# A change to a kernel

A Trainium2 kernel in raw Bass. Each change is traced through the code before it is run; then its result is given, and at the end why.

## The inputs

From the reference program:

~~~python
D_MODEL = 2048
BATCH = 1
SEQ = 256
DEPTH = 2
N_A_LAYERS = DEPTH // 2
N_B_LAYERS = DEPTH - N_A_LAYERS
RMS_EPS = 1e-6
L2_EPS = 1e-6
NEG_INF = -1e30
FORCE_SCORE = 1e4
GDN_QK_HEADS = 16
GDN_V_HEADS = 32
GDN_HEAD_DIM = 128
GDN_QK_DIM = GDN_QK_HEADS * GDN_HEAD_DIM
GDN_V_DIM = GDN_V_HEADS * GDN_HEAD_DIM
GDN_CONV_DIM = 2 * GDN_QK_DIM + GDN_V_DIM
GDN_CONV = 4
GDN_CHUNK = 64
GDN_IN_DIM = GDN_CONV_DIM + GDN_V_DIM + 2 * GDN_V_HEADS
NSA_HEADS = 16
NSA_KV_GROUPS = 4
NSA_HEADS_PER_GROUP = NSA_HEADS // NSA_KV_GROUPS
NSA_HEAD_DIM = 128
NSA_Q_DIM = NSA_HEADS * NSA_HEAD_DIM
NSA_IN_DIM = NSA_Q_DIM + 3 * NSA_HEADS
NSA_KV_DIM = 6 * NSA_KV_GROUPS * NSA_HEAD_DIM
CMP_BLOCK = 32
CMP_STRIDE = 16
CMP_HIDDEN = 256
SEL_BLOCK = 64
SEL_COUNT = 16
WINDOW = 512
Q_BLOCK = 128
SEL_RATIO = SEL_BLOCK // CMP_STRIDE
SEL_OVERLAP_W = (1.0, 2.0, 2.0, 2.0, 1.0)
FFN_HIDDEN = -(-8 * D_MODEL // (3 * 256)) * 256
kernel_name = "yoco_gdn_nsa_hybrid"
~~~

The reference program's inputs, by name, type and shape:

~~~text
x: float32 [1, 256, 2048]
mixer_norm_g: float32 [2, 2048]
ffn_norm_g: float32 [2, 2048]
ffn_w_gate_up: float32 [2, 2048, 11264]
ffn_w_down: float32 [2, 5632, 2048]
gdn_w_in: float32 [1, 2048, 12352]
gdn_conv_w: float32 [1, 4, 8192]
gdn_a_log: float32 [1, 32]
gdn_dt_bias: float32 [1, 32]
gdn_out_norm_g: float32 [1, 128]
gdn_w_out: float32 [1, 4096, 2048]
kv_norm_g: float32 [2048]
kv_w: float32 [2048, 3072]
cmp_pos: float32 [32, 128]
cmp_w1_k: float32 [4096, 256]
cmp_w2_k: float32 [256, 128]
cmp_w1_v: float32 [4096, 256]
cmp_w2_v: float32 [256, 128]
nsa_w_in: float32 [1, 2048, 2096]
nsa_w_out: float32 [1, 2048, 2048]
final_norm_g: float32 [2048]
~~~

## The kernel

This version passes the check below. Parts that the changes do not touch are left out, as marked.

~~~python
import concourse.bass as bass
from concourse import mybir
from contextlib import ExitStack
P = 128
SEQ, DM = 256, 2048
NT = SEQ // P
KT = DM // P
COLS = 512
CHK = 4
CHUNK = CHK * COLS
PIECE = CHUNK // 2
WS = 4
HEADS = 32
GROUPS = 8
FFN_H = 5632
FBLK = FFN_H // COLS
KVG = 4
CB = 15
CMPB = 32
EPS = 1e-6
RAWS = 4
LEVELS, QUADS = 6, 4
STEP_UPS = LEVELS + 1
C_GDN = 16 * GROUPS
C_FFN = 12 * FBLK
C_KV, C_CMP, C_ATT = 24, 8, 32
B_FFN0 = C_GDN
B_KV = B_FFN0 + C_FFN
B_CMP = B_KV + C_KV
B_ATT = B_CMP + C_CMP
B_FFN1 = B_ATT + C_ATT
CHUNKS = B_FFN1 + C_FFN
FFN_PIECE = {"11": 0, "21": 1, "13": 0, "24": 0, "pa": 2, "pb": 3}
FFN_ORDER = 4 * ["11 21 13 24 pa pb"]
FFN_OPS = [(kind, j, 4 * j + FFN_PIECE[kind]) for j in range(4) for kind in FFN_ORDER[j].split()] +     [("d", n, 16 + n) for n in range(8)]
# ... lines 36 to 41 stand in the diff
def surplus(o):
    return MORE * ((o >= O_KV - 8) + (o >= O_END - 8))
K_ID, K_TRI, K_ONE = [P * i for i in range(3)]
K_EPS = 3 * P
K_NH = K_EPS + 1
K_EARLY = 3 * P + 16
K_CAP, K_STRT, K_M1, K_M1T, K_LV = [K_EARLY + P * i for i in range(5)]
K_I32 = K_LV + QUADS * 32
K_C1 = K_I32 + 32
K_D1 = K_C1 + 32
K_D0 = K_D1 + P
K_CD = K_D1 + 2 * P
K_CV = K_CD + NT * CB
K_SL = K_CV + NT * CB
K_END = K_SL + 16
A_CONV, A_GAIN = 0, GROUPS * 32
A_ALOG = A_GAIN + 5 * KT
A_DT = A_ALOG + HEADS
A_ONG = A_DT + HEADS
A_POS = A_ONG + 1
A_END = A_POS + CMPB
GW = 36
AW = 28
PREP, SOLVE, OUT, ONCE = "prep", "solve", "out", "once"
# ... lines 66 to 74 left out
    if it not in GDN_PIECES:
# ... lines 76 to 86 left out
    for it in sorted(GDN_PIECES):
# ... lines 88 to 96 left out
def gdn_acc(it, part, n):
    return ACCS.get((it, part, n), 0) if isinstance(it, int) and it in GDN_PIECES else GDN_ACC.get(part, 0)
# ... lines 99 to 102 left out
def gdn_table(which, text):
    return sorted([(int(hs), name, GDN_PAIR.get(name), which) for hs, *names in (line.split() for line in
# ... lines 105 to 246 left out
def gdn_steps(it, hs):
    table = {0: FIRST_STEPS, 1: SOLVE_1 + PREP_1, LATE_Z: SOLVE_7 + PREP_7, GROUPS: LAST_STEPS,
             GROUPS + 1: []}.get(it) if isinstance(it, int) else None
# ... lines 250 to 252 left out
def att_run(part, g, lo=0, hi=8):
    return [(part, g, n) for n in range(lo, hi)]
# ... lines 255 to 263 left out
def att_table(text):
    return [(int(at), name, ATT_PAIR.get(name)) for at, *names in (line.split() for line in text.strip().split("\n"))
# ... lines 266 to 281 left out
def att_steps(it, at):
    table = {0: ATT_ONCE, KVG + 1: []}.get(it, ATT_CHAIN)
    return [(name, p, it if name == "q_t" or it == 0 else it - 1) for s, name, p in table
            if s == at and not (name == "q_t" and it == KVG)]
class Phase:
    def __init__(self, start, lists, lo=0, hi=0, body=()):
        self.start, self.lo, self.hi = dict(start), lo, hi
        self.per = {k: sum(q == k for q, _ in body) for k in start}
        self.base, self.index = {}, {}
        n = dict(start)
        its = sorted([i for i in lists if i < lo]) + (["body"] if hi > lo else []) + sorted(i for i in lists if i >= hi)
        for i in its:
            self.base[i] = dict(n)
# ... lines 295 to 299 left out
            times = hi - lo if i == "body" else 1
            n = {k: n[k] + times * seen[k] for k in n}
        self.end = n
    def before(self, name, it):
        key = it if isinstance(it, int) and it in self.base else "body"
        pair, at = self.index[key][name]
        value = self.base[key][pair] + at
        return value if key != "body" else (it - self.lo) * self.per[pair] + value
    def after(self, name, it):
        return self.before(name, it) + 1
def gdn_uses(it):
    uses, slots = [], gdn_slots(it)
    key = it if it in (0, 1, LATE_Z, GROUPS, GROUPS + 1) else None
    for hs in range(32):
        part, n = slots.get(hs, (None, 0))
# ... lines 315 to 318 left out
        uses += [(f"x{p}", m) for m, p, _ in gdn_steps(key, hs) if p is not None]
# ... lines 320 to 327 left out
    for at in range(16):
# ... lines 329 to 347 left out
FFN0 = Phase(NORM1.end, {0: ffn_uses(True, False), FBLK - 1: ffn_uses(True, True), FBLK: ffn_uses(False, True)}, 1, FBLK - 1,
# ... lines 349 to 355 left out
FFN1 = Phase(NORM4.end, {0: ffn_uses(True, False), FBLK - 1: ffn_uses(True, True), FBLK: ffn_uses(False, True)}, 1, FBLK - 1,
             ffn_uses(True, True))
class Chain:
    def __init__(self, eng, semaphore):
        self.eng, self.sem, self.n, self.seen = eng, semaphore, 0, 0
    def link(self, instruction):
        instruction.then_inc(self.sem, 1)
        self.n, self.seen = self.n + 1, self.seen + 1
        self.eng.wait_ge(self.sem, self.n)
    def loop(self, lo, hi, per, body):
        base = self.n
        with self.eng.Fori(lo, hi) as it:
            self.n, self.seen = (it - lo) * per + base, 0
            body(it)
            assert self.seen == per, (self.seen, per)
        self.n = base + (hi - lo) * per
def build(nc, stream, consts, params, tails, w2, gfin, x, xt, out):
    f32, f32r = mybir.dt.float32, mybir.dt.float32r
    ALU, ACT, AX = mybir.AluOpType, mybir.ActivationFunctionType, mybir.AxisListType
    MUL, ADD, SUB = ALU.mult, ALU.add, ALU.subtract
# ... lines 376 to 379 left out
    rows_dram = nc.dram_tensor("gdn_rows", (GROUPS, 1024), f32, kind="Internal").ap()
    def sb(name, shape, dt=f32):
        return ctx.enter_context(nc.sbuf_tensor(name, shape, dt))
    def sem(name):
        return ctx.enter_context(nc.semaphore(name))
    def psum(name):
        return ctx.enter_context(nc.psum_tensor(name, [P, NT * COLS], f32))
    with ctx:
        RAW = sb("RAW", [P, RAWS, PIECE])
        W_HI, W_LO = (sb(n, [P, WS, PIECE], f32r) for n in ("W_HI", "W_LO"))
        X_HI, X_LO = (sb(n, [P, KT * SEQ], f32r) for n in ("X_HI", "X_LO"))
# ... lines 391 to 400 left out
        def w(off, n):
            return WORK[:, off:off + n]
# ... lines 403 to 412 left out
            c = r if c is None else c
            return units(ap)[32 * r:32 * r + 32, :, 32 * c:32 * c + 32]
        def band(ap, r, n=32):
            return units(ap)[32 * r:32 * r + n, :, :]
        def odd(ap):
            return ap.rearrange("p u (a two n) -> p u a two n", two=2, n=32)[:, :, :, 1, :]
        def every(at, n=8):
            return K[:, at:at + P].unsqueeze(1).broadcast_to([P, n, P])
        ident, tri, ones = K[:, K_ID:K_ID + P], K[:, K_TRI:K_TRI + P], K[:, K_ONE:K_ONE + P]
        ong_col = PRM[:, A_ONG:A_ONG + 1]
        eps_col, minus_half = K[:, K_EPS:K_EPS + 1], K[:, K_NH:K_NH + 8]
        sumsq_c, rstd_c, rstd_q = SM[:, 0:2], SM[:, 2:4], SM[:, 4:6]
        osum_c, ors_c = SM[:, 8:16], SM[:, 16:24]
        tokraw = w(0, 1024)
        cin = WORK[:, 1024:1024 + 4 * 259].rearrange("p (b n) -> p b n", n=259)
        VN, QK1 = sb("VN", [P, 1024]), sb("QK1", [P, 512])
        vin = [VN[:, u * P:(u + 1) * P] for u in range(8)]
        cq, cv, qkn, vb, E, ES, N, AT, UF, zs = [w(2064 + 1024 * i, 1024) for i in range(10)]
        S, kd = w(2064 + 10240, 512), w(2064 + 10752, 512)
        tailraw = w(7 * 1024, 1024)
        XT = w(2064, KT * SEQ)
        junk = w(8 * 1024, DM)
        sg, hid = w(0, 1024), w(1024, 1024)
# ... lines 436 to 441 stand in the diff
        b0 = 4672
        tkv, kvT = [w(b0, 1024), w(b0 + 1024, 1024)], [w(b0 + 2048, 1024), w(b0 + 3072, 1024)]
        KV_TO = {0: kvT[0], 1: kvT[1], 2: kT[0], 4: kT[1]}
        XP, hc, hcT = w(b0 + 4096, 2048), w(b0 + 6144, 512), w(b0 + 6656, 256)
        w2s, tailraw2 = w(b0 + 7168, 512), w(b0 + 7680, KT * 64)
        qtok, qT, sm1_a, p1T, oacc, tmpo = [w(b0 + 1024 * i, 1024) for i in range(6)]
        sm0_a, p0T = w(b0 + 6144, 512), w(b0 + 6656, 512)
        sm1, sm0 = (sm1_a, VN[:, :]), (sm0_a, QK1[:, :])
        pcT = WORK[0:CB, b0 + 7168:b0 + 8192]
        scc, scb, small = w(b0 + 8192, 120), w(b0 + 8320, 120), w(b0 + 8448, 64)
        gsig = w(b0 + 8512, 96)
        hn = tiles2(w(8 * 1024, NT * DM))
        gfs = w(2 * 1024, DM)
        fin_junk, fin_parts = w(4 * 1024, NT * DM), SM[:, 8:16]
        (in_head, in_const, in_masks, sm_zero, x_first, tail_in, w2_in, fin_in, pad_zero, hi_ready, lo_ready, w_used, x_hi, sumsq, rstd, tail_hi, tail_lo,
         gate_abs, gate_exp, gate_ea, gate_ln, gate_g, gate_cum, gate_fac, rows_out, rows_in, conv_done, silu_done, sq_done, rb_done,
         qkn_done, qk1_done, cw_ready, gp_ready, dif_done, exp_done, n_ready, n_hi, n_strict, tu_fill, tu_ready, nc_done, nm_done, u_turned, u_ready, osq_done, osum_done,
         ors_done, o_scaled, act_hi, xp_done, xp_hi, xp_lo, mx_done, p_exp, sc_max, sc_exp, pc_ready,
         att_done, fin_mean, y_dve, y_act, out_done, dve_chain, pool_chain,
         t_done, m1_out, mix, silu_f, hid_done, z_step, z_hi, z_lo, act_lo) = (sem(n) for n in (
             "in_head in_const in_masks sm_zero x_first tail_in w2_in fin_in pad_zero hi_ready lo_ready w_used x_hi sumsq rstd tail_hi tail_lo "
             "gate_abs gate_exp gate_ea gate_ln gate_g gate_cum gate_fac rows_out rows_in conv_done silu_done sq_done rb_done "
             "qkn_done qk1_done cw_ready gp_ready dif_done exp_done n_ready n_hi n_strict tu_fill tu_ready nc_done nm_done u_turned u_ready osq_done osum_done "
             "ors_done o_scaled act_hi xp_done xp_hi xp_lo mx_done p_exp sc_max sc_exp pc_ready "
             "att_done fin_mean y_dve y_act out_done dve_chain pool_chain "
# ... lines 467 to 473 stand in the diff
        side_out = [sem(f"side_out{i}") for i in range(2)]
        def wait_past(eng, semaphore, n):
            if not (isinstance(n, int) and n == 0):
                eng.wait_ge(semaphore, n)
        def gdn_c(it):
            counts = {n: len(gdn_slots(n)) for n in range(GROUPS + 2)}
            return sum(counts[n] for n in range(it)) if isinstance(it, int) else it * 32 + (counts[0] + counts[1] - 64)
        def gdn_pieces(it):
            slots = gdn_slots(it if isinstance(it, int) else 2)
            return {hs: (*slots[hs], h) for h, hs in enumerate(sorted(slots))}
        def gdn_act(g):
            return (B_HI, B_LO) if isinstance(g, int) and g == GROUPS - 2 else (A_HI, A_LO)
        def gdn_done(eng, name, it):
            eng.wait_ge(side_out[GDN_PAIR[name]], GDN.after(name, it))
        def ffn_c(ob, it):
# ... lines 489 to 494 stand in the diff
            last = isinstance(it, int) and it == FBLK - 1
            return (("d", e - 32, e - 32) if last else FFN_OPS[e - 32]), 1
        def att_act(g):
            return (TR, UR) if g % 2 else (A_HI, A_LO)
        def att_last(g):
            return O_ATT + 1 + [p for it in ATT_PIECES for p in it].index(("out", g, 7))
        def raw_piece(h):
            return RAW[:, h % RAWS, :]
        def products(pe, c, h, acc, hi, lo, first, last, base=0):
            pe.wait_ge(lo_ready, c + (h + 1))
            for q in range(2):
                for t in range(NT):
                    dst = ACC[acc][:, t * COLS:(t + 1) * COLS]
                    at = (base + 2 * (h % 2) + q) * SEQ + t * P
                    wh, wl = (b[:, h % WS, q * COLS:(q + 1) * COLS] for b in (W_HI, W_LO))
                    nc.tensor.matmul(dst, hi[:, at:at + P], wh, start=first and h % 2 == 0 and q == 0, stop=False)
                    nc.tensor.matmul(dst, hi[:, at:at + P], wl, start=False, stop=False)
                    m = nc.tensor.matmul(dst, lo[:, at:at + P], wh, start=False, stop=last and h % 2 == 1 and q == 1)
            m.then_inc(w_used, 1)
        def turn(pairs, p):
            for to, src in pairs:
                m = nc.tensor.transpose(SIDE[p][:, to:to + P], src, ident)
            m.then_inc(side_full[p], 1)
# ... lines 518 to 567 left out
        def gdn_step_tensor(pe, name, p, g, it):
# ... lines 569 to 572 left out
            kind, lv = name[0], int(name[1:]) if name[1:].isdigit() else None
# ... lines 574 to 615 left out
            elif kind == "y":
# ... lines 617 to 628 left out
            elif kind == "t":
# ... lines 630 to 672 left out
        def gdn_tensor(pe, it):
            c, pieces = gdn_c(it), gdn_pieces(it)
            first, last = (isinstance(it, int) and it == n for n in (0, GROUPS + 1))
            for hs in range(32):
                part, n, h = pieces.get(hs, (None, 0, 0))
# ... lines 678 to 696 left out
        def three(dst, hi, lo, wh, wl, start, stop):
            nc.tensor.matmul(dst, hi, wh, start=start, stop=False)
            nc.tensor.matmul(dst, hi, wl, start=False, stop=False)
            return nc.tensor.matmul(dst, lo, wh, start=False, stop=stop)
        def up_products(pe, c, e):
            kind, j, _ = FFN_OPS[e]
            pe.wait_ge(lo_ready, c + (e + 1))
            m1, m6, m7, m5 = (ACC[i][:, k * COLS:(k + 1) * COLS] for i in range(2) for k in range(2))
            c11, c12, c21, c22 = (SIDE[1 - i][:, k * COLS:(k + 1) * COLS] for i in range(2) for k in range(2))
            kt = 4 * j + (2 if kind[0] == "p" else 0)
# ... lines 707 to 712 left out
            todo = {"11": [(m1, a11, 0, f, l), (c12, z3, 1, f, False)],
# ... lines 714 to 718 left out
                    "pb": [(c12, a11, 0, False, l), (c22, a21, 0, False, l), (c11, a12, 1, False, l),
                           (c21, a22, 1, False, l)]}[kind]
            for dst, (hi, lo), half, start, stop in todo:
                wh, wl = (b[:, e % WS, half * COLS:(half + 1) * COLS] for b in (W_HI, W_LO))
                m = three(dst, hi, lo, wh, wl, start, stop)
            m.then_inc(w_used, 1)
        def ffn_tensor(pe, ph, ob, norm, it, nxt):
            c = ffn_c(ob, it)
            first = isinstance(it, int) and it == 0
            final_ = isinstance(it, int) and it == FBLK
# ... lines 729 to 743 left out
            for k in range(0 if first else 4):
                pe.wait_ge(acc_out[k % 2], ph.before(f"down{k}", it))
                if k == 0:
                    pe.wait_ge(act_lo, it + (FBLK if ph is FFN1 else 0))
                if k == 3 and not final_:
                    pe.wait_ge(hid_done, it + (FBLK - 1 if ph is FFN1 else 0))
# ... lines 750 to 773 left out
        def compress_tensor(pe):
            for kv in range(2):
                pe.wait_ge(xp_lo, kv + 1)
                pe.wait_ge(acc_out[kv], CMP.before(f"hid{kv}", 0))
                for k in range(8):
                    h = 8 * kv + k
                    pe.wait_ge(lo_ready, O_CMP + h + 1)
# ... lines 781 to 787 left out
                    m.then_inc(w_used, 1)
# ... lines 789 to 873 left out
            for at in range(16):
                if at < len(pieces):
                    part, g, n = pieces[at]
                    h, k = ATT_BASE[it] + at, n // 2
                    if part == "q":
                        if n == 0:
                            pe.wait_ge(acc_out[g % 2], ATTN.before(f"q{g}", g))
                        if n % 2 == 0 and g == 0:
                            pe.wait_ge(side_out[k % 2], NORM3.after(f"norm{k}", 0))
                        products(pe, O_ATT, h, g % 2, X_HI, X_LO, k == 0, k == 3, 4 * k)
                    else:
                        if n % 2 == 0:
                            pe.wait_ge(acc_out[k % 2], ATTN.before(f"out{g}{k}", it))
                        if n == 0:
                            pe.wait_ge(side_out[0], ATTN.after(f"o_t{g}", g + 1))
                        products(pe, O_ATT, h, k % 2, *att_act(g), True, True)
                        if n % 2 and k and g == KVG - 1:
                            norm_tensor(pe, NORM4, k - 1, ((k - 1) % 2, ATTN.after(f"out{g}{k - 1}", it)))
                for name, p, g in att_steps(it, at):
                    att_step_tensor(pe, name, p, g, it)
            if it == KVG + 1:
                norm_tensor(pe, NORM4, 3, (1, ATTN.after(f"out{KVG - 1}3", it)))
        def split_hi(act, c, h):
# ... lines 897 to 903 stand in the diff
        def take_out(act, p, n, dst, src=None, func=ACT.Copy, **more):
            act.wait_ge(side_full[p], n)
            nc.scalar.activation(dst, SIDE[p][:, :] if src is None else src, func, **more).then_inc(side_out[p], 1)
        def stripe_out(acc, dst, scale, func=ACT.Copy):
            for t in range(NT):
                i = nc.scalar.activation(dst[:, t * COLS:(t + 1) * COLS], ACC[acc][:, t * COLS:(t + 1) * COLS], func,
                                         scale=scale[:, t:t + 1])
            i.then_inc(acc_out[acc], 1)
        def norm_scalar(act, norm, nth, r, gain):
            act.wait_ge(side_full[r % 2], norm.after(f"norm{r}", 0))
            for q in range(4):
                kt = 4 * r + q
                i = nc.scalar.activation(X_HI[:, kt * SEQ:(kt + 1) * SEQ], SIDE[r % 2][:, q * SEQ:(q + 1) * SEQ],
                                         ACT.Copy, scale=PRM[:, A_GAIN + gain * KT + kt:A_GAIN + gain * KT + kt + 1])
            i.then_inc(x_hi, 1)
        def first_scalar(act, r):
            act.wait_ge(xt_in[r], 16)
            for kt in range(4 * r, 4 * r + 4):
                at = slice(kt * SEQ, (kt + 1) * SEQ)
                i = nc.scalar.activation(X_HI[:, at], XT[:, at], ACT.Copy, scale=PRM[:, A_GAIN + kt:A_GAIN + kt + 1])
            i.then_inc(x_hi, 1)
        def squares(act, nth, ready, to):
            for p in range(2):
# ... lines 927 to 934 left out
        def act_in_scalar(act, p, n, used, gain=1.0, to=None):
            act.wait_ge(w_used, used)
# ... lines 937 to 940 left out
        def tail_scalar(act, nth, raw):
            act.wait_ge(tail_in, 16 * nth + 16)
            for half, buf in enumerate((A_HI, A_LO)):
                i = nc.scalar.activation(pairs64(buf)[:, :, 0, :], units(raw[:, half * 512:half * 512 + 512], 64), ACT.Copy)
            i.then_inc(tail_hi, 1)
        def gdn_step_scalar(act, name, p, g, it, used):
            n = GDN.after(name, it) if p is not None else None
            kind, lv = (name[0], int(name[1:])) if name[1:].isdigit() else (name, None)
# ... lines 949 to 1024 left out
            elif kind == "y":
# ... lines 1026 to 1036 left out
            elif kind == "t" and lv >= QUADS:
# ... lines 1038 to 1046 left out
            elif kind == "u":
# ... lines 1048 to 1071 left out
        def gdn_scalar(act, it):
# ... lines 1073 to 1078 left out
            for hs in range(32):
                part, n, h = pieces.get(hs, (None, 0, 0))
# ... lines 1081 to 1084 left out
                if part in ("qk", "v", "z") and n == 7:
                    act.wait_ge(w_used, c + (h + 1))
# ... lines 1087 to 1089 left out
                        wait_past(act, o_scaled, LATE_Z if isinstance(it, int) and it == GROUPS else it)
                        stripe_out(gdn_acc(it, part, n), zs, rstd_c, ACT.Silu)
                    else:
                        stripe_out(gdn_acc(it, part, n), tokraw, rstd_c)
                if part == "out" and n % 2 and n > 1 and last:
                    norm_scalar(act, NORM1, 1, n // 2 - 1, 1)
                for name, p, w_ in gdn_steps(it, hs):
                    gdn_step_scalar(act, name, p, it - 1 if w_ == SOLVE else it, it, a_free)
                if part:
                    split_hi(act, c, h + WS)
            if last:
                norm_scalar(act, NORM1, 1, 3, 1)
                squares(act, 1, GDN.end, [junk, junk])
        def stripe_squares(act, ph, k):
            act.wait_ge(acc_out[k % 2], ph.after(f"down{k}", FBLK))
            for t in range(NT):
                nc.scalar.activation(fin_junk[:, (2 * k + t) * COLS:(2 * k + t + 1) * COLS],
                                     H[:, t, k * COLS:(k + 1) * COLS], ACT.Square,
                                     accum_out=fin_parts[:, 4 * t + k:4 * t + k + 1]).then_inc(sumsq, 1)
        def ffn_hi(act, ph, base, ob, it, e):
            (kind, j, piece), wrap = ffn_ahead(it, e)
            act.wait_ge(w_used, ffn_c(ob, it) + (e + 1 - WS))
            dst = W_HI[:, e % WS, :]
            if kind in ("13", "24"):
# ... lines 1114 to 1121 stand in the diff
        def sums_done(ph, it, wrap):
            return it * 12 + (12 * (wrap - 1) + (12 * (FBLK - 1) if ph is FFN1 else 0))
        def gate_out(act, buf, t):
            nc.scalar.activation(sg[:, t * COLS:(t + 1) * COLS].rearrange("p (h n) -> p h n", h=2),
                                 buf.rearrange("p (h two n) -> p h two n", h=2, two=2)[:, :, 0, :], ACT.Silu,
                                 scale=rstd_c[:, t:t + 1]).then_inc(silu_f, 1)
        def ffn_scalar(act, ph, base, ob, it, nrm, nxt):
            c = ffn_c(ob, it)
            first, final_ = (isinstance(it, int) and it == n for n in (0, FBLK))
            late = FBLK - 1 if ph is FFN1 else 0
            for k in range(8 if first else 0):
                for half in range(2):
                    h = 2 * k + half
                    if h + WS < 16:
                        split_hi(act, c, h + WS)
                    else:
                        ffn_hi(act, ph, base, ob, 1, h + WS - 16)
                if k == 3:
                    act.wait_ge(w_used, c + 8)
                    act.wait_ge(acc_out[1], ph.before("up", it))
                    act.wait_ge(rstd, nrm)
                    stripe_out(0, sg, rstd_c, ACT.Silu)
                if k == 4:
# ... lines 1145 to 1147 left out
            for e in range(0 if first or final_ else 24):
                if e == 20:
                    act.wait_ge(w_used, c + 19)
                    nc.scalar.activation(c_add[:, 0:COLS], ACC[0][:, 0:COLS], ACT.Copy).then_inc(m1_out, 1)
                ffn_hi(act, ph, base, ob, it, e + WS)
            for k in range(0 if first else 4):
# ... lines 1154 to 1159 left out
                for half in range(2):
# ... lines 1161 to 1163 left out
                    else:
                        ffn_hi(act, ph, base, ob, it, e + WS)
# ... lines 1166 to 1169 left out
            if not final_:
                if first:
                    take_out(act, 0, ph.after("hid_t", it), hid_t)
                act.wait_ge(w_used, c + (16 if first else 32))
# ... lines 1174 to 1184 left out
        def kv_scalar(act):
            act.wait_ge(rstd, 3)
            for s in range(6):
# ... lines 1188 to 1194 left out
                act.wait_ge(w_used, O_KV + 8 * s + 8)
# ... lines 1196 to 1198 left out
        def blocks_hi(act, kv):
            act.wait_ge(w_used, O_CMP - (0 if kv else 4))
# ... lines 1201 to 1204 left out
        def compress_scalar(act):
            blocks_hi(act, 1)
            for kv in range(2):
                for k in range(8):
                    split_hi(act, O_CMP, 8 * kv + k + WS)
                act.wait_ge(w_used, O_CMP + 8 * kv + 8)
# ... lines 1211 to 1252 left out
        def att_scalar(act, it):
            pieces = ATT_PIECES[it]
            for at in range(16):
                part, g, n = pieces[at] if at < len(pieces) else (None, 0, 0)
                if part == "q" and n == 7:
                    act.wait_ge(w_used, O_ATT + ATT_BASE[it] + at + 1)
# ... lines 1259 to 1268 left out
        def split_lo(dve, c, h):
# ... lines 1270 to 1272 left out
            nc.vector.tensor_tensor(W_LO[:, h % WS, :], raw_piece(h), W_HI[:, h % WS, :].bitcast(f32),
                                    SUB).then_inc(lo_ready, 1)
        def first_vector(dve, r):
            dve.wait_ge(x_hi, r + 1)
            for kt in range(4 * r, 4 * r + 4):
                at = slice(kt * SEQ, (kt + 1) * SEQ)
                i = nc.vector.scalar_tensor_tensor(X_LO[:, at], XT[:, at], PRM[:, A_GAIN + kt:A_GAIN + kt + 1],
                                                   X_HI[:, at].bitcast(f32), MUL, SUB)
            i.then_inc(x_first, 1)
        def norm_vector(dve, norm, nth, r, gain):
            dve.wait_ge(x_hi, 4 * nth + r + 1)
            for q in range(4):
                kt = 4 * r + q
                at = slice(kt * SEQ, (kt + 1) * SEQ)
                i = nc.vector.scalar_tensor_tensor(X_LO[:, at], SIDE[r % 2][:, q * SEQ:(q + 1) * SEQ],
                                                   PRM[:, A_GAIN + gain * KT + kt:A_GAIN + gain * KT + kt + 1],
                                                   X_HI[:, at].bitcast(f32), MUL, SUB)
            i.then_inc(side_out[r % 2], 1)
        def add_to_h(dve, n, acc, stripe):
            dve.wait_ge(w_used, n)
            dst = H[:, :, stripe * COLS:(stripe + 1) * COLS]
            nc.vector.tensor_tensor(dst, dst, tiles2(ACC[acc][:, :]), ADD).then_inc(acc_out[acc], 1)
        def act_in_vector(dve, p, nth, gain=None, to=None):
            dve.wait_ge(act_hi, nth)
            to_hi, to_lo = to or (A_HI, A_LO)
            hi = to_hi[:, :].bitcast(f32)
            if gain is None:
                i = nc.vector.tensor_tensor(to_lo[:, :], SIDE[p][:, :], hi, SUB)
            else:
                i = nc.vector.scalar_tensor_tensor(to_lo[:, :], SIDE[p][:, :], gain, hi, MUL, SUB)
            i.then_inc(side_out[p], 1)
        def tail_vector(dve, nth, raw):
            dve.wait_ge(tail_hi, nth + 1)
            for half, buf in enumerate((A_HI, A_LO)):
                i = nc.vector.tensor_tensor(pairs64(buf)[:, :, 1, :], units(raw[:, half * 512:half * 512 + 512], 64),
                                            pairs64(buf)[:, :, 0, :].bitcast(f32), SUB)
# ... lines 1309 to 1315 left out
        def conv(link, dst, nth, blocks, taps):
            for tap in taps:
                for b in blocks:
                    wc = CW[:, 16 * nth + 4 * b + tap:16 * nth + 4 * b + tap + 1]
                    d, src = dst[:, b * SEQ:(b + 1) * SEQ], cin[:, b, tap:tap + SEQ]
                    i = nc.vector.scalar_tensor_tensor(d, src, wc, d, MUL, ADD)
# ... lines 1322 to 1344 left out
        def gates2_vector(dve, link, n):
# ... lines 1346 to 1351 left out
            nc.vector.tensor_tensor(kdx, gcl[:, 64:96], gcl[:, 0:32], SUB).then_inc(gate_cum, 1)
# ... lines 1353 to 1363 left out
        def gdn_step_vector(dve, link, name, p, g, it):
            n = GDN.after(name, it) if p is not None else None
            kind, lv = (name[0], int(name[1:])) if name[1:].isdigit() else (name, None)
# ... lines 1367 to 1383 left out
            elif name == "dif":
                dve.wait_ge(rows_in, (g + 1) * 16)
                dve.wait_ge(gp_ready, g + 1)
                for u in range(8):
                    part = E[:, u * P:(u + 1) * P]
                    i = nc.vector.scalar_tensor_tensor(part, part, GP[:, 16 + u:17 + u], K[:, K_CAP:K_CAP + P],
                                                       SUB, ALU.min)
# ... lines 1391 to 1394 left out
            elif name == "kkqk":
# ... lines 1396 to 1398 left out
                for of, buf in ((1, N), (0, AT)):
                    src = pairs[:, :, of, :].unsqueeze(2).broadcast_to([P, 4, 2, P])
                    i = nc.vector.tensor_tensor(buf.rearrange("p (a b n) -> p a b n", b=2, n=P), src, e4, MUL)
# ... lines 1402 to 1428 left out
            elif kind == "t" and lv < QUADS:
                dve.wait_ge(side_full[p], n)
                for r in range(4):
                    part, w_ = (quad(buf, *at).rearrange("p u (a two n) -> p u a two n", two=2, n=2 << lv)[:, :, :, 0, :]
                                for buf, at in ((TR[:, :], (r, r)), (side[:, :], (0, r))))
                    i = nc.vector.tensor_tensor(part, part.bitcast(f32), w_, SUB)
                i.then_inc(side_out[p], 1)
            elif kind == "u":
# ... lines 1437 to 1440 left out
                for r, c in {4: ((1, 0), (3, 2)), 5: ((2, 0), (2, 1), (3, 0), (3, 1))}.get(lv, ()):
                    i = nc.vector.transpose(quad(UF, c, r), quad(t_, r, c))
                i.then_inc(u_turned, 1)
            elif name == "nw":
                dve.wait_ge(side_full[p], n)
                dve.wait_ge(u_ready, g * STEP_UPS + STEP_UPS)
                link(nc.vector.scalar_tensor_tensor(UF, TR[:, :].bitcast(f32), -1.0, side[:, :], MUL, SUB))
# ... lines 1448 to 1471 left out
                dve.wait_ge(ors_done, g + 1)
                nc.vector.tensor_tensor(units(ES), units(ES), each(ors_c), MUL).then_inc(o_scaled, 1)
            elif name == "o_t":
                act_in_vector(dve, p, g + 1, ong_col, to=gdn_act(g))
        def gdn_vector(dve, link, it):
            c, pieces = gdn_c(it), gdn_pieces(it)
            first, last = (isinstance(it, int) and it == n for n in (0, GROUPS + 1))
            for hs in range(32):
                part, n, h = pieces.get(hs, (None, 0, 0))
                if first and hs == 5:
                    dve.wait_ge(in_const, 16)
                    tail_vector(dve, 0, tailraw)
                if part in ("out", "old") and n % 2:
                    add_to_h(dve, c + (h + 1), gdn_acc(it, part, n), n // 2)
                    if part == "out" and n > 1 and last:
                        norm_vector(dve, NORM1, 1, n // 2 - 1, 1)
                for name, p, w_ in gdn_steps(it, hs):
                    gdn_step_vector(dve, link, name, p, it - 1 if w_ == SOLVE else it, it)
                if part:
                    split_lo(dve, c, h + WS)
            if last:
                norm_vector(dve, NORM1, 1, 3, 1)
        def ffn_lo(dve, ph, base, ob, it, e):
# ... lines 1495 to 1505 stand in the diff
        def weight_sum(dve, ph, base, ob, it, e, n):
# ... lines 1507 to 1519 stand in the diff
                dve.wait_ge(t_done, done + n)
                a = (t13 if n == 1 else t24)[:, 0:COLS]
                b = (b11_22 if n == 1 else b12_21)[:, COLS:2 * COLS]
                i = nc.vector.tensor_tensor(t24[:, (n - 1) * COLS:n * COLS], a, b, ADD)
            i.then_inc(t_done, 1)
        def token_sums(dve, ph, norm, nth, k):
            n = 4 * nth
            x4 = x_sum.rearrange("p (j a n) -> p a j n", j=4, a=4)
            a11, a21, a12, a22 = (x4[:, i] for i in range(4))
            z5, z7, z6, z3 = (z_sum[:, i * COLS:(i + 1) * COLS].rearrange("p (j n) -> p j n", j=4) for i in range(4))
            if k == 2:
                for r in range(2):
                    dve.wait_ge(side_out[r], norm.after(f"norm{2 + r}", 0))
                hi, lo = (b[:, :].rearrange("p (j a n) -> p j a n", j=4, a=2)[:, :, 0, :] for b in (X_HI, X_LO))
                nc.vector.tensor_tensor(x_sum.rearrange("p (j n) -> p j n", j=4), hi.bitcast(f32), lo.bitcast(f32),
                                        ADD).then_inc(z_step, 1)
            elif k == 3:
                dve.wait_ge(z_step, n + 1)
                nc.vector.tensor_tensor(z5, a21, a22, SUB).then_inc(z_step, 1)
                nc.vector.tensor_tensor(z7, a11, a21, SUB)
                dve.wait_ge(z_step, n + 2)
                nc.vector.tensor_tensor(z6, a11, z5, SUB).then_inc(z_step, 1)
                dve.wait_ge(z_step, n + 3)
                nc.vector.tensor_tensor(z3, a12, z6, SUB).then_inc(z_step, 1)
            elif k == 4:
                for i in range(2):
                    dve.wait_ge(z_hi, 2 * nth + i + 1)
                    nc.vector.tensor_tensor(Z_LO[i][:, :], z_sum[:, i * 1024:(i + 1) * 1024],
                                            Z_HI[i][:, :].bitcast(f32), SUB).then_inc(z_lo, 1)
        def ffn_vector(dve, ph, base, ob, norm, it, hi0, nxt, link=None):
            c = ffn_c(ob, it)
            first, final_ = (isinstance(it, int) and it == n for n in (0, FBLK))
            nth = 1 if ph is FFN1 else 0
            late = (FBLK - 1) * nth
            for k in range(8 if first else 0):
                token_sums(dve, ph, norm, nth, k)
                if k == 7:
                    dve.wait_ge(acc_out[0], ph.after("gate", it))
                    dve.wait_ge(w_used, c + 16)
# ... lines 1559 to 1563 left out
                for half in range(2):
                    h = 2 * k + half
                    if h + WS < 16:
                        split_lo(dve, c, h + WS)
                        for n in range(2):
                            if h + WS + 2 - n == 16:
                                weight_sum(dve, ph, base, ob, 1, 0, n)
                    else:
                        ffn_lo(dve, ph, base, ob, 1, h + WS - 16)
            def hid_lo():
                dve.wait_ge(act_hi, it + hi0)
                nc.vector.tensor_tensor(A_LO[:, :], hid_t, A_HI[:, :].bitcast(f32), SUB).then_inc(act_lo, 1)
            if final_:
                hid_lo()
            for e in range(0 if first or final_ else 24):
                if e == 20:
                    hid_lo()
                if e == 22:
                    dve.wait_ge(w_used, c + 22)
                    dve.wait_ge(m1_out, it + late)
                    nc.vector.tensor_tensor(dif, ACC[0][:, COLS:2 * COLS], c_add[:, 0:COLS], SUB).then_inc(acc_out[0], 1)
                ffn_lo(dve, ph, base, ob, it, e + WS)
                if e == 22:
                    m7, m5 = ACC[1][:, 0:COLS], ACC[1][:, COLS:2 * COLS]
                    dve.wait_ge(acc_out[0], ph.after("m16", it))
                    nc.vector.tensor_tensor(c_add[:, 1024:1024 + COLS], m7, dif, SUB).then_inc(mix, 1)
                    nc.vector.tensor_tensor(c_add[:, COLS:1024], m5, dif, ADD)
                    dve.wait_ge(mix, it + late)
                    nc.vector.tensor_tensor(c_add[:, 1024 + COLS:2048], m5, c_add[:, 1024:1024 + COLS],
                                            SUB).then_inc(acc_out[1], 1)
            for k in range(0 if first else 4):
                if k == 0 and not final_:
                    dve.wait_ge(acc_out[1], ph.after("m57", it))
                    dve.wait_ge(w_used, c + 24)
# ... lines 1598 to 1607 left out
                for half in range(2):
# ... lines 1609 to 1613 left out
                    else:
                        ffn_lo(dve, ph, base, ob, it, e + WS)
                if final_ and nxt and k:
                    norm_vector(dve, nxt[0], nxt[1], k - 1, nxt[2])
                if final_ and not nxt:
                    if k == 0:
                        dve.wait_ge(fin_in, 16)
                    dve.wait_ge(acc_out[k % 2], ph.after(f"down{k}", FBLK))
# ... lines 1622 to 1637 left out
        def blocks_vector(dve, kv):
            src = kvT[kv].rearrange("p (g n r) -> p g n r", g=KVG, r=16)
            dst = XP[:, 0:CMPB * 60].rearrange("p (h r g n) -> p h r g n", h=2, g=KVG, n=CB)
            for half in range(2):
                for gq in range(KVG):
                    tok = src[:, gq, half:half + CB, :].rearrange("p n r -> p r n")
# ... lines 1644 to 1654 left out
        def blocks_rest(dve, kv):
            dve.wait_ge(xp_hi, kv + 1)
            for half, dst in enumerate((X_HI, X_LO)):
                part = pairs60(dst, kv)
                i = nc.vector.tensor_tensor(part[:, :, 1, :], units(XP[:, half * 960:half * 960 + 960], 60),
                                            part[:, :, 0, :].bitcast(f32), SUB)
# ... lines 1661 to 1676 left out
        def att_step_vector(dve, link, name, p, g, it):
            n = ATTN.after(f"{name}{g}", it) if p is not None else None
            b = "ab".find(name[-1])
            if name == "gates_f":
# ... lines 1681 to 1684 left out
                for t in range(NT):
                    for br in range(3):
                        src = gsig[:, t * 48 + br * 16:t * 48 + br * 16 + 16].rearrange("p (g h) -> p g h", h=4)
                        nc.vector.tensor_copy(gv[:, :, br * 8 + t * 4:br * 8 + t * 4 + 4], src)
# ... lines 1689 to 1719 left out
            elif name == "scc":
                dve.wait_ge(side_out[1], ATTN.after(f"sc0a{g}", it))
                link(nc.vector.reduce_max(cmx, units(scc, CB), axis=AX.X))
                nc.vector.tensor_tensor(units(scc, CB), units(scc, CB), each(cmx, 8, CB), SUB).then_inc(sc_max, 1)
# ... lines 1724 to 1734 left out
            elif name == "o_t":
                act_in_vector(dve, p, g + (GROUPS + FBLK + 1), to=att_act(g))
# ... lines 1737 to 1761 left out
        def _(sp):
            def load_xt(r):
                cols = slice(4 * r * SEQ, 4 * (r + 1) * SEQ)
                sp.dma_start(XT[:, cols], xt[:, cols]).then_inc(xt_in[r], 16)
            def load_piece(chunk, k):
                at = k % 2 * PIECE
                sp.dma_start(RAW[:, k % RAWS, :], stream[chunk][:, at:at + PIECE]).then_inc(raw_full[k % RAWS], 16)
            sp.dma_start(PRM[:, :], params).then_inc(in_head, 16)
            load_xt(0)
            load_piece(0, 0)
            load_piece(0, 1)
            load_xt(1)
            load_piece(1, 2)
            load_piece(1, 3)
            load_xt(2)
            load_xt(3)
            for t in range(NT):
                sp.dma_start(H[:, t, :], x[t * P:(t + 1) * P, :]).then_inc(x_in[t], 16)
            sp.dma_start(K[:, 0:K_EARLY], consts[:, 0:K_EARLY]).then_inc(in_const, 16)
            sp.dma_start(tailraw, tails[:, 0:KT * 64]).then_inc(tail_in, 16)
            for k in range(RAWS):
                sp.wait_ge(lo_ready, k + 1)
                load_piece(2 + k // 2, RAWS + k)
            sp.dma_start(K[:, K_EARLY:], consts[:, K_EARLY:]).then_inc(in_masks, 16)
            def feed(first, end, more=0):
                with sp.Fori(2 * first // RAWS, 2 * end // RAWS) as i:
                    for k in range(RAWS):
# ... lines 1789 to 1812 stand in the diff
                sp.dma_start(out[0:P, cols], hn[:, 0, cols]).then_inc(out_done, 16)
                sp.wait_ge(y_act, half + 1)
                sp.dma_start(out[P:SEQ, cols], hn[:, 1, cols]).then_inc(out_done, 16)
            sp.wait_ge(out_done, 16 * 4)
        @block.tensor
        def _(pe):
            gdn_tensor(pe, 0)
            pe.wait_ge(pad_zero, 1)
            gdn_tensor(pe, 1)
            with pe.Fori(2, LATE_Z) as it:
                gdn_tensor(pe, it)
            gdn_tensor(pe, LATE_Z)
            gdn_tensor(pe, GROUPS)
            gdn_tensor(pe, GROUPS + 1)
            ffn_tensor(pe, FFN0, O_FFN0, NORM1, 0, None)
            pe.wait_ge(z_lo, 2)
            with pe.Fori(1, FBLK - 1) as it:
                ffn_tensor(pe, FFN0, O_FFN0, NORM1, it, None)
            ffn_tensor(pe, FFN0, O_FFN0, NORM1, FBLK - 1, None)
            ffn_tensor(pe, FFN0, O_FFN0, NORM1, FBLK, NORM2)
            kv_tensor(pe)
            compress_tensor(pe)
            for r in range(4):
                norm_tensor(pe, NORM3, r, None)
            for it in range(KVG + 2):
                att_tensor(pe, it)
            ffn_tensor(pe, FFN1, O_FFN1, NORM4, 0, None)
            pe.wait_ge(z_lo, 4)
            with pe.Fori(1, FBLK - 1) as it:
                ffn_tensor(pe, FFN1, O_FFN1, NORM4, it, None)
            ffn_tensor(pe, FFN1, O_FFN1, NORM4, FBLK - 1, None)
            ffn_tensor(pe, FFN1, O_FFN1, NORM4, FBLK, None)
        @block.scalar
        def _(act):
# ... lines 1847 to 1855 left out
            with act.Fori(2, LATE_Z) as it:
# ... lines 1857 to 1861 left out
            with act.Fori(1, FBLK - 1) as it:
                ffn_scalar(act, FFN0, B_FFN0, O_FFN0, it, 2, None)
            ffn_scalar(act, FFN0, B_FFN0, O_FFN0, FBLK - 1, 2, None)
            ffn_scalar(act, FFN0, B_FFN0, O_FFN0, FBLK, 2, (NORM2, 2, 2))
# ... lines 1866 to 1872 left out
            ffn_scalar(act, FFN1, B_FFN1, O_FFN1, 0, 4, None)
            with act.Fori(1, FBLK - 1) as it:
                ffn_scalar(act, FFN1, B_FFN1, O_FFN1, it, 4, None)
            ffn_scalar(act, FFN1, B_FFN1, O_FFN1, FBLK - 1, 4, None)
            ffn_scalar(act, FFN1, B_FFN1, O_FFN1, FBLK, 4, None)
        @block.vector
        def _(dve):
# ... lines 1880 to 1896 left out
            with dve.Fori(1, FBLK - 1) as it:
                ffn_vector(dve, FFN0, B_FFN0, O_FFN0, NORM1, it, GROUPS, None)
            ffn_vector(dve, FFN0, B_FFN0, O_FFN0, NORM1, FBLK - 1, GROUPS, None)
            ffn_vector(dve, FFN0, B_FFN0, O_FFN0, NORM1, FBLK, GROUPS, (NORM2, 2, 2))
# ... lines 1901 to 1907 left out
            done = GROUPS + FBLK + KVG
            ffn_vector(dve, FFN1, B_FFN1, O_FFN1, NORM4, 0, done, None)
            with dve.Fori(1, FBLK - 1) as it:
                ffn_vector(dve, FFN1, B_FFN1, O_FFN1, NORM4, it, done, None)
            ffn_vector(dve, FFN1, B_FFN1, O_FFN1, NORM4, FBLK - 1, done, None)
            ffn_vector(dve, FFN1, B_FFN1, O_FFN1, NORM4, FBLK, done, None, chain.link)
        @block.gpsimd
        def _(pool):
# ... lines 1916 to 1918 left out
            with pool.Fori(1, GROUPS + 1) as it:
# ... lines 1920 to 1955 left out
def layout(inputs):
# ... lines 1957 to 1962 left out
    stream = np.empty((CHUNKS, P, CHUNK), np.float32)
    at = 0
    def put(parts):
        nonlocal at
        for q in parts:
            stream[at] = q
# ... lines 1969 to 1971 left out
    for it in range(GROUPS + 2):
# ... lines 1973 to 1984 left out
    def ffn(l):
        gu, dn = inputs["ffn_w_gate_up"][l], inputs["ffn_w_down"][l]
        for j in range(FBLK + 1):
# ... lines 1988 to 1991 left out
            elif j < FBLK:
# ... lines 1993 to 2005 left out
    for part, g, n in (piece for it in ATT_PIECES for piece in it if piece[2] % 2 == 0):
        put(chunked(nin, [2 * n], g * COLS) if part == "q" else chunked(nout, [4 * g], n // 2 * COLS))
    ffn(1)
    assert at == CHUNKS
# ... lines 2010 to 2031 left out
    return {"stream": stream, "consts": constants(), "params": prm, "tails": f(tails), "w2": f(w2), "gfin": f(gfin),
            "x": f(inputs["x"][0]),
            "xt": f(inputs["x"][0].T.reshape(KT, P, SEQ).transpose(1, 0, 2).reshape(P, -1))}
def kernel(**inputs):
# ... lines 2036 to 2040 left out
    args = [nc.dram_tensor(k, a.shape, mybir.dt.float32, kind="ExternalInput").ap() for k, a in arrays.items()]
    out = nc.dram_tensor("out", (SEQ, DM), mybir.dt.float32, kind="ExternalOutput").ap()
# ... lines 2043 to 2045 left out
~~~

## The check

Each version is built for the chip and then run in the instruction-level simulator with its race detector on. The run must end, and the outputs must be finite and agree with the reference within bounds. A version can fail by a data race, a semaphore race, a deadlock, NaN or inf, wrong values, a read of memory that it has not written, or a refusal by the build. The simulator fills memory that was never written with NaN and refuses most reads of bytes that still belong to an earlier tile. The race detector takes semaphore waits and drains, with what follows from them, as order. Queue order serves between TensorE's matmuls and transposes, except in the row-tile case below; on another engine it does not order a compute instruction's write after an earlier compute instruction's read, whatever the distance. It also counts as data races, when nothing orders them, two engines on one PSUM bank and 32-partition quadrant, reads included; two matmuls from different row tiles of one tiling mode into one bank and quadrant; and two Pool instructions in which different Q7 cores both read or both write the same 16 partitions, the cores being counted from each operand's start partition. A wait on an engine's compute instruction covers its earlier compute instructions. Most reads of SBUF or PSUM bytes last written under another tensor's name are refused, padding included.

## Change 1, to the kernel above

~~~diff
--- before.py
+++ after.py
@@ -36,6 +36,7 @@
 FFN_AT = {op[:2]: e for e, op in enumerate(FFN_OPS)}
 RAW_FREE = [FFN_AT[kind, j] for j in range(4) for kind in ("11", "21", "pa", "pb")] + [24 + n for n in range(8)]
 MORE = 8 * (FBLK - 1)
+RING = 6
 O_FFN0 = 2 * B_FFN0
 O_KV, O_CMP, O_ATT, O_FFN1 = [2 * b + MORE for b in (B_KV, B_CMP, B_ATT, B_FFN1)]
 O_END = 2 * CHUNKS + 2 * MORE
@@ -436,6 +437,7 @@
         t13, t24, c_add, dif, c_sum = w(4096, 1024), w(5120, 1024), w(8192, 2048), w(7168, 512), w(10240, 2048)
         hid_t, z_sum, x_sum = w(12288, 1024), w(6144, 2048), w(10240, 2048)
         Z_HI, Z_LO = (TR, UR), (NR, YQ)
+        raw_more = [w(2048, 1024), w(3072, 1024)]
         kcT, vc = w(0, 64), WORK[0:CB, 64:576]
         kT = [w(576, 1024), w(1600, 1024)]
         vS = [w(2624, 1024), w(3648, 1024)]
@@ -467,7 +469,7 @@
              "t_done m1_out mix silu_f hid_done z_step z_hi z_lo act_lo").split())
         x_in = [sem(f"x_in{i}") for i in range(NT)]
         xt_in = [sem(f"xt_in{i}") for i in range(4)]
-        raw_full = [sem(f"raw_full{i}") for i in range(RAWS)]
+        raw_full = [sem(f"raw_full{i}") for i in range(RING)]
         acc_out = [sem(f"acc_out{i}") for i in range(2)]
         side_full = [sem(f"side_full{i}") for i in range(2)]
         c_out = [sem(f"c_out{i}") for i in range(NT)]
@@ -489,6 +491,16 @@
             return {0: ob, FBLK: ob + 32 * FBLK - 40}[it] if isinstance(it, int) and it in (0, FBLK) else it * 32 + (ob - 16)
         def ffn_raw(base, it):
             return it * 24 + (2 * base - 8)
+        def raw_at(base, it, wrap, kind, piece):
+            if kind == "d" and wrap:
+                tile, sem_, n = raw_piece(piece), raw_full[piece % RAWS], 4 * (FBLK - 1) + piece // RAWS + 1
+                return tile, sem_, 16 * n + ffn_loads(base)
+            s = piece % RING
+            tile = RAW[:, s, :] if s < RAWS else raw_more[s - RAWS]
+            n = it * 64 + (64 * (wrap - 1) + 16 * (piece // RING + 1))
+            return tile, raw_full[s], n + (ffn_loads(base) if s < RAWS else 64 * (FBLK - 1) * (base == B_FFN1))
+        def ffn_loads(base):
+            return (2 * base + 16) * (16 // RAWS) - (32 * (FBLK - 1) if base == B_FFN1 else 0)
         def ffn_ahead(it, e):
             if e < 32:
                 return FFN_OPS[e], 0
@@ -897,7 +909,7 @@
             if isinstance(c, int) and c + h >= O_END:
                 return
             more = surplus(c + h) if isinstance(c, int) else 0
-            act.wait_ge(raw_full[h % RAWS], (c - more if more else c) * (16 // RAWS) + 16 * (h // RAWS + 1))
+            act.wait_ge(raw_full[h % RAWS], (c - 2 * more if more else c) * (16 // RAWS) + 16 * (h // RAWS + 1))
             if not (isinstance(c, int) and c + h < WS):
                 act.wait_ge(w_used, c + (h + 1 - WS))
             nc.scalar.activation(W_HI[:, h % WS, :], raw_piece(h), ACT.Copy).then_inc(hi_ready, 1)
@@ -1114,8 +1126,8 @@
                 act.wait_ge(t_done, sums_done(ph, it, wrap) + (3 * j + (1 if kind == "13" else 3)))
                 src = t13 if kind == "13" else t24
             else:
-                act.wait_ge(raw_full[piece % RAWS], (ffn_raw(base, it) + 24 * wrap) * (16 // RAWS) + 16 * (piece // RAWS + 1))
-                src = raw_piece(piece)
+                src, full, n = raw_at(base, it, wrap, kind, piece)
+                act.wait_ge(full, n)
                 if kind == "21":
                     dst, src = dst[:, 0:COLS], src[:, COLS:2 * COLS]
             nc.scalar.activation(dst, src, ACT.Copy).then_inc(hi_ready, 1)
@@ -1495,11 +1507,11 @@
             (kind, j, piece), wrap = ffn_ahead(it, e)
             dve.wait_ge(hi_ready, ffn_c(ob, it) + (e + 1))
             hi, lo = W_HI[:, e % WS, :].bitcast(f32), W_LO[:, e % WS, :]
+            raw = raw_at(base, it, wrap, kind, piece)[0]
             if kind == "21":
-                nc.vector.tensor_tensor(lo[:, 0:COLS], raw_piece(piece)[:, COLS:2 * COLS], hi[:, 0:COLS],
-                                        SUB).then_inc(lo_ready, 1)
+                nc.vector.tensor_tensor(lo[:, 0:COLS], raw[:, COLS:2 * COLS], hi[:, 0:COLS], SUB).then_inc(lo_ready, 1)
             else:
-                src = {"13": t13, "24": t24}.get(kind, raw_piece(piece))
+                src = {"13": t13, "24": t24}.get(kind, raw)
                 nc.vector.tensor_tensor(lo, src, hi, SUB).then_inc(lo_ready, 1)
             for n in range(3):
                 weight_sum(dve, ph, base, ob, it, e + 2 - n, n)
@@ -1507,13 +1519,13 @@
             (kind, j, piece), wrap = ffn_ahead(it, e)
             if kind != "11":
                 return
-            b11_22, b12_21 = raw_piece(piece), raw_piece(piece + 1)
+            b11_22, b12_21 = (raw_at(base, it, wrap, kind, p)[0] for p in (piece, piece + 1))
             done = sums_done(ph, it, wrap) + 3 * j
             if n < 2:
                 dve.wait_ge(lo_ready, ffn_c(ob, it) + (e - 3 + n))
             if n == 0:
                 for p in (piece, piece + 1):
-                    dve.wait_ge(raw_full[p % RAWS], (ffn_raw(base, it) + 24 * wrap) * (16 // RAWS) + 16 * (p // RAWS + 1))
+                    dve.wait_ge(*raw_at(base, it, wrap, kind, p)[1:])
                 i = nc.vector.tensor_tensor(tiles2(t13), tiles2(b11_22),
                                             b12_21[:, 0:COLS].unsqueeze(1).broadcast_to([P, 2, COLS]), ADD)
             else:
@@ -1789,24 +1801,30 @@
                         sp.wait_ge(lo_ready, i * RAWS + (k - RAWS + 1 + more))
                         load_piece(i * (RAWS // 2) + k // 2, k)
             def feed_ffn(base, ob):
-                def next_piece(it, p):
-                    sp.wait_ge(lo_ready, ffn_c(ob, it) + (RAW_FREE[p - RAWS] + 1 if p >= RAWS else p - RAWS + 1))
-                    load_piece(it * 12 + (base - 4 + p // 2), p)
-                with sp.Fori(1, FBLK) as it:
+                def next_piece(it, p, free):
+                    tile, full, _ = raw_at(base, 1, 0, "", p)
+                    sp.wait_ge(lo_ready, ffn_c(ob, it) + free)
+                    at = p % 2 * PIECE
+                    sp.dma_start(tile, stream[it * 12 + (base - 4 + p // 2)][:, at:at + PIECE]).then_inc(full, 16)
+                free = [p - RING + 1 for p in range(RING)] + [RAW_FREE[p] + 1 for p in range(24 - RING)]
+                for p in range(24):
+                    next_piece(1, p, p - RAWS + 1 if p < RAWS else free[p])
+                with sp.Fori(2, FBLK) as it:
                     for p in range(24):
-                        next_piece(it, p)
+                        next_piece(it, p, free[p])
+                for p in range(8):
+                    sp.wait_ge(lo_ready, ffn_c(ob, FBLK) + 24 + (free[p] if p < RAWS else p - RAWS + 1))
+                    load_piece(base + C_FFN - 4 + p // 2, p)
             feed(RAWS, B_FFN0 + 8)
             feed_ffn(B_FFN0, O_FFN0)
-            feed(B_KV - 4, B_KV + 8, MORE)
+            feed(B_KV, B_KV + 8, MORE)
             sp.wait_ge(w_used, O_KV)
             sp.wait_ge(sumsq, 6)
             sp.dma_start(w2s, w2).then_inc(w2_in, 16)
             sp.dma_start(tailraw2, tails[:, KT * 64:]).then_inc(tail_in, 16)
             feed(B_KV + 8, B_FFN1 + 8, MORE)
-            sp.wait_ge(w_used, O_FFN1)
+            feed_ffn(B_FFN1, O_FFN1)
             sp.dma_start(gfs, gfin).then_inc(fin_in, 16)
-            feed_ffn(B_FFN1, O_FFN1)
-            feed(CHUNKS - 4, CHUNKS, 2 * MORE)
             for half in range(2):
                 cols = slice(half * 1024, (half + 1) * 1024)
                 sp.wait_ge(y_dve, half + 1)
~~~

### Trace

1. Hunks in order.
 - `RING = 6` is added.
 - `raw_more` is two [P,1024] tiles at WORK columns 2048–3071 and 3072–4095.
 - `raw_full` grows from 4 to 6 semaphores.
 - `raw_at` and `ffn_loads` give tile, semaphore and count for each FFN piece.
 - `split_hi` subtracts `2 * more`.
 - `ffn_hi`, `ffn_lo` and `weight_sum` take tile and wait from `raw_at`.
 - `feed_ffn` loads 24 pieces for it=1, then a loop for it=2..10, then 8 final pieces.
 - `feed(B_KV - 4, ...)` becomes `feed(B_KV, ...)`, and `feed(CHUNKS - 4, ...)` goes.
 - The `gfs` load moves behind FFN1's feed, and `sp.wait_ge(w_used, O_FFN1)` goes.

2. Constants. FBLK=11, MORE=80, B_FFN0=128, B_KV=260, B_FFN1=324, CHUNKS=456; O_FFN0=256, O_KV=600, O_FFN1=728, O_END=1072. `ffn_c(ob,1)=ob+16`, `ffn_c(ob,10)=ob+304`, `ffn_c(ob,11)=ob+312`. Pieces 0–15 belong to the up ops (j=0..3), 16–23 to `d` ops 24–31. The last block has eight more `d` pieces, at ops ob+336 to ob+343.

3. Do the new tiles overlap live FFN buffers? `sg` is 0–1023, `hid` 1024–2047, `t13` 4096–5119, `t24` from 5120, `z_sum` 6144–8191, `c_add` from 8192, `c_sum`/`x_sum` from 10240, `hid_t` from 12288. Columns 2048–4095 hold none of these, only `gfs`, which is a final-phase buffer. The piece size is 1024 floats, so the shape fits.

4. Who owned columns 2048–4095 before FFN0? `cin`'s last columns, `cq`, `cv` and XT. Piece 4 of it=1 is the first load there, behind `lo_ready` ≥ ob+16-1 = ob+15. That is DVE's low split of op 14, so earlier DVE work is covered. The split waits for `hi_ready`, which covers earlier ACT work. The high copy waits for `w_used` ≥ c + h + 1 - 4 = ob+11, which covers PE's matmuls up to op 10 and everything PE did before. GDN accesses on these three engines are thus ordered. Pool's late lines are left out, so nothing is claimed of them.

5. Before FFN1 the same columns hold `kT` (576–2623) and `vS` (2624–4671). The same chain from `lo_ready` = 728+15 to `w_used` = 728+11 covers attention's reads on PE. No hole is visible there.

6. Slot reuse in the first trip. p=0..3 use `p - RAWS + 1`: counts ob+13..ob+16. Slot 0 was last held by block 0's piece 12, whose split brings `lo_ready` to ob+13. These match. p=6 goes to slot 0 with `RAW_FREE[0] + 1` = 1: ob+17, the split of op "11" of it=1, which is piece 0's last split.

7. Could `weight_sum` still be reading a piece when it is freed? For a "11" op at e, n=0 is issued after the split of e-2, n=1 after that of e-1, and n=2 after that of e. Piece 4j is read by n=0 and n=1, both before op e's split on DVE. Piece 4j+1 is read by n=0 and n=2, and is freed at "21" (op e+1), later on DVE. A wait on a DVE instruction covers its earlier ones, so both frees are sound.

8. Middle trips. For p=0..5 `free` is -5..0 against c(it). The ring's previous holders are pieces 18–23, ops 26–31 of the block before, whose splits give c(it-1)+27..+32, that is c(it)-5..c(it). For p=10 the holder is piece 4, freed at op 6. Slots 4 and 5 receive pieces 4,5,10,11,16,17,22,23, four loads each per block, as `it * 64` counts.

9. Semaphore counts. FFN0: block 0 ends after 272 pieces, 68 loads per RAW slot; `ffn_loads` = 272*4 = 1088 = 68*16. The first ring load is then 69, and `raw_at(it=1, wrap=0)` gives 16+1088. FFN1: 664*4-320 = 2336 = 146*16; with FFN0 having loaded 20 fewer per slot (40 instead of 60), 166-20=146. `raw_full[4]` and `[5]` start FFN1 at 640, and `64 * (FBLK - 1)` adds 640. Wrapped `d` piece 0 waits for 16*41+1088, load 109 of slot 0, which is 68+40+1.

10. `split_hi` surplus. At h=28, c=ob+312 of FFN0: c-160 = 408, 408*4+16*8 = 1760 = 110*16. Slot 0 has 68+40+2 = 110 loads there. At KV's first piece, (600-160)*4+16 = 1776 = 111*16, the next load. FFN1's tail: 1040-320 = 720, 2880+128 = 188*16; loads are 146+40+2 = 188. All agree.

11. Final eight pieces. Chunks `base + C_FFN - 4 + p // 2` are the last four. p=0..3 wait for ob+336-5+p; RAW slots 0–3 hold pieces 18–21, ops 26–29, split at ob+331..334. p=4..7 wait for ob+337..340, after final pieces 0..3. `feed(B_KV, ...)` then starts at i=130 with 520+80-3 = 597 for k=0: the split of op 596, final piece 4. Exact.

12. Can two loads on one semaphore be in flight, so that a wait is met by the wrong one? The Trainium skill's DMA page warns that such a wait can pass early. Every reload of a slot waits for a split that follows a wait on the previous load's full count, and each slot has its own semaphore. Closed.

13. Deadlock? SP issues in order. `weight_sum` at DVE count c+6j-1 needs pieces 4j and 4j+1; the later was freed by op 6j-7, count c+6j-6, already met. Across blocks, at e=30 (count c+31) piece 1 needs c+28. The load order rises in its thresholds, except p=3 (ob+16) before p=4 (ob+15) in the first trip. In block 0, the n=0 sum comes after op 14's split (`h + WS + 2 == 16`), count ob+15, and needs only p=0,1 (ob+13, ob+14). No cycle.

14. `gfs` moved: it overwrites `raw_more`. SP's last wait is `lo_ready` ≥ ob+340, past op 31 of it=10 (ob+336), the last reader of piece 23; ACT's read precedes through `hi_ready`. DVE's `fin_in` wait comes in the final block, and block 10 already splits up to e=35, count ob+340, so the load can be issued. The removed `w_used` wait is implied.

15. After FFN0 `kT` and `vS` are written over the ring tiles. ACT's KV output waits for `w_used` ≥ O_KV+8, after the splits that read the ring. Writers in left-out lines cannot be checked.

16. Legality: DMA into SBUF, ACT and DVE reads of SBUF at partition 0, two more semaphores. `raw_at` with a loop variable only adds and multiplies by constants. Nothing there is refused.

17. Weighing: no fault was found. The riskiest new access is the DMA into WORK 2048–4095, first at FFN entry and last as `gfs`; `sp.wait_ge(lo_ready, ffn_c(ob, it) + free)` and the ob+340 wait close it. The forecast is that the version passes.

Verdict before the run: it passes the check (chance of passing: 86 in 100).

### Result

The version passed the check. It also gave the right result on a Trainium2 chip.

## Why change 1 passed

A near version failed with a data race:

~~~text
RaceCondition: Single-core race (core 0)
READ(RAW) without proper synchronization with prior op WRITE(RAW) that updates raw_full0 to 2352, but this READ only waited on raw_full0 >= 2336. The prior op is SDMA packets on HWDGE queue of SP (qSPDynamicHW) engines 0,1,2,3,4,5,6,7,8,9,10,11,12,13,14,15 (#676 on engine 0).
Prior Instruction I-503 :  SP DMACopy wait:S[lo_ready]>=741 out=[dt.float32@RAW_set:[[4096, 128], [1, 1024]]] in=[dt.float32@stream_set+87031808:[[2048, 128], [1, 1024]]] queue=qSPDynamicHW mode=Copy oob_is_err=True cce_op=AluOpType.bypass single_packet=False ant_dge_precooked=True  update:S[raw_full0]+=16
[cut]
~~~

From that version to this one:

~~~diff
--- before.py
+++ after.py
@@ -501,5 +501,5 @@
             return tile, raw_full[s], n + (ffn_loads(base) if s < RAWS else 64 * (FBLK - 1) * (base == B_FFN1))
         def ffn_loads(base):
-            return (2 * base + 16) * (16 // RAWS) - (64 // RAWS * 2 * (FBLK - 1) * (RING - RAWS) if base == B_FFN1 else 0)
+            return (2 * base + 16) * (16 // RAWS) - (32 * (FBLK - 1) if base == B_FFN1 else 0)
         def ffn_ahead(it, e):
             if e < 32:
~~~

The easiest place to break is the count in `raw_at`. FFN0's 240 ring pieces now put 40 loads on each `RAW` slot instead of 60. The base of every FFN1 wait on these four semaphores must therefore drop by 20 loads, or 320. The line `(32 * (FBLK - 1) if base == B_FFN1 else 0)` gives 320, so `ffn_loads(B_FFN1)` is 664*4 - 320 = 2336 and piece 0 of it=1 waits for 2352. From KV up to FFN1's block 0, `split_hi` takes off the same extra 320 through `c - 2 * more` in place of `c - more`.

The near version subtracted 64 // 4 * 2 * 10 * 2 = 640. That left 2016, so piece 0 waited for 2032, a count passed long before. The message fits: I-503 waits for `lo_ready` 741 = 728 + 13, its source offset 87031808 is chunk 332 = 12 + 324 - 4, and it raises `raw_full0` to 2352. The 2336 the read did have is likely `split_hi`'s wait for block 0's piece 12, (728 - 160)*4 + 64. The cut message does not name the reader; likely it is `ffn_hi` or `weight_sum`.

The deciding rule is in the message, and the Trainium skill's DMA page agrees: a wait on a load's semaphore shows that the loaded bytes have landed only if it reaches that load's own full increment. On `raw_full0` the cumulative target must reach 16 times the number of loads up to and including that one.

The trace in hindsight. The forecast was right. Step 9 decided it: 2656 - 320 = 2336 = 146*16, with 640 already on `raw_full[4]` and `raw_full[5]`; step 10 found the same 188 loads at FFN1's tail. Steps 4 and 15 left Pool's lines and some writers open because those lines are left out; the pass means the checker met no race there. Step 5 likewise rests on attention code that is partly left out. The near run confirms the base count that step 9 derived.

To carry over. When a deeper buffer ring spreads loads over more semaphores, recount the loads per semaphore and check every later cumulative wait on the old ones, including the second use of the same phase. A target that is too low is already met and lets a read run before its load.
